# A change to a kernel

A Trainium2 kernel in raw Bass. Each change is traced through the code before it is run; then its result is given, and at the end why.

## The inputs

From the reference program:

~~~python
D_MODEL = 1024
BATCH = 1
SEQ = 256
DEPTH = 1
CHUNK = 64
D_MIX = D_MODEL
ATTN_HEADS = 8
ATTN_KV_HEADS = 2
HEAD_DIM = 64
ATTN_GROUP = ATTN_HEADS // ATTN_KV_HEADS
WINDOW = 128
WIN_CHUNKS = WINDOW // CHUNK
BAND = (WIN_CHUNKS + 1) * CHUNK
D_ATTN = ATTN_HEADS * HEAD_DIM
D_KV = ATTN_KV_HEADS * HEAD_DIM
POOL_WINDOWS = (2, 4, 8, 16)
POOL_GROUPS = len(POOL_WINDOWS)
D_POOL = D_MIX - D_ATTN
POOL_GROUP_DIM = D_POOL // POOL_GROUPS
D_IN = D_ATTN + 2 * D_KV + D_POOL
REL_BUCKETS = 32
REL_MAX_DIST = 128
PEER_KEYS = 128
PEER_EXPERTS = PEER_KEYS * PEER_KEYS
PEER_HEADS = 8
PEER_TOPK = 16
PEER_QDIM = 256
PEER_HALF = PEER_QDIM // 2
PEER_TOKEN_BLOCK = 128
EPS = 1e-6
NEG_INF = -1e30
N_HEADS = 8
HEAD_DIM_2 = D_MODEL // N_HEADS
ATTN_WIDTH = N_HEADS * HEAD_DIM_2
ROT_DIM = HEAD_DIM_2 // 4
ROPE_THETA = 500000.0
MOBA_BLOCK = 256
MOBA_TOPK = 3
Q_CHUNK = 32
LRU_WIDTH = D_MODEL
LRU_BLOCKS = 4
LRU_BLOCK_WIDTH = LRU_WIDTH // LRU_BLOCKS
CONV_WIDTH = 4
LRU_C = 8.0
def setup_inputs(seed=0):
    out = dict(first_inputs(seed))
    for name, value in second_inputs(seed + 1).items():
        if name != "x":
            out[name + "_2"] = value
    return out
def setup_inputs(seed=0):
    import zlib
    import numpy as np
    out = dict(_drawn_inputs(seed))
    spreads = {}
    factors = {'norm1_g': 3.441,
     'q_norm_g': 8.0,
     'k_norm_g': 8.0,
     'attn_sinks': 8.0,
     'pool_scale': 11.863,
     'norm2_g': 56.696,
     'b_rg_a_2': 64.0,
     'b_rg_i_2': 64.0,
     'rel_bias': 3.382,
     'attn_pre_norm_2': 6.232,
     'attn_post_norm_2': 32.027,
     'conv_b_2': 43.223,
     'mlp_pre_norm_2': 28.8,
     'mlp_post_norm_2': 33.855}
    for name, (base, spread) in spreads.items():
        noise = np.random.default_rng([zlib.crc32(name.encode()), seed]).standard_normal(out[name].shape)
        drawn = base * np.exp(spread * noise) if base else spread * noise
        out[name] = jnp.asarray(drawn.astype(out[name].dtype))
    for name, factor in factors.items():
        out[name] = (out[name] * factor).astype(out[name].dtype)
    return out
~~~

## The kernel

This version passes the check below. Parts that the changes do not touch are left out, as marked.

~~~python
import math
from contextlib import ExitStack
import numpy as np
import concourse.bass as bass
from concourse import mybir
F32 = mybir.dt.float32
F32R = mybir.dt.float32r
U32 = mybir.dt.uint32
ALU = mybir.AluOpType
ACT = mybir.ActivationFunctionType
AX = mybir.AxisListType.X
P = 128
SEQ = 256
NT = SEQ // P
D = 1024
NC_ = D // P
# ... lines 17 to 19 left out
HEADS = 8
# ... lines 21 to 28 left out
PH = 8
TOPK = 16
NKEYS = 128
SLOTS = NT * TOPK
TOPK_STAGES = 17
ROT = 32
HD2 = 128
RING = 4
SPLIT = 4
AHEAD = 3
# ... lines 39 to 47 stand in the diff
    a = ap.unsqueeze(axis)
# ... lines 49 to 54 stand in the diff
        def sb(name, shape, dt=F32):
            return ctx.enter_context(nc.sbuf_tensor(name, shape, dt))
        def sem(name):
            return ctx.enter_context(nc.semaphore(name))
        ps = ctx.enter_context(nc.psum_tensor("ps", [P, 8, 512], F32))
        def banks(b, n=1):
            return ps[:, b:b + n, :].rearrange("p b n -> p (b n)")
        ring = sb("ring", [P, RING, 1024])
        x = sb("x", [P, NT, D])
        xn = sb("xn", [P, NT, D])
        w_hl = sb("w_hl", [P, SPLIT, 2, 1024], F32R)
        xT = sb("xT", [P, 2, NC_, SEQ], F32R)
        with nc.sbuf_tensor("arena", [P, 16384], F32) as arena:
            pass
        sb("arena_lower", [P, 12288])
        yT = sb("yT", [P, 2, NC_, SEQ], F32R)
        arena2 = sb("arena2", [P, 6144])
        bias = sb("bias", [P, HEADS, SEQ])
        causal = sb("causal", [P, SEQ])
# ... lines 74 to 83 stand in the diff
        ssq = sb("ssq", [P, NT])
        root_spare = sb("root_spare", [P, 1])
        eps_col = sb("eps_col", [P, 1])
        root = sb("root", [P, NT])
        rinv = sb("rinv", [P, NT])
# ... lines 89 to 100 left out
        def view(buf, at, *dims):
            n = math.prod(dims)
            names = " ".join(f"d{i}" for i in range(len(dims)))
            return buf[:, at:at + n].rearrange(
                f"p ({names}) -> p {names}", **{f"d{i}": v for i, v in enumerate(dims)})
# ... lines 106 to 120 left out
        projT = view(arena, 0, 48, SEQ)
# ... lines 122 to 124 left out
        subk = view(arena2, 4096, 2 * PH, NKEYS)
        xc = view(arena2, 0, 8, SEQ)
        Rg = view(arena2, 2048, 8, SEQ)
# ... lines 128 to 136 stand in the diff
                return arena[:, 2560 + 512 * g:3072 + 512 * g]
            if g < 4:
                return arena[:, 2048 + 512 * g:2560 + 512 * g]
# ... lines 140 to 166 left out
        cols_ld, srow_ld, row_ld, cst_ld = map(sem, ("cols_ld", "srow_ld", "row_ld", "cst_ld"))
        rel_st, bias_ld, out_st = map(sem, ("rel_st", "bias_ld", "out_st"))
        w_ready = [sem(f"w_ready{i}") for i in range(RING)]
        w_used, w_hi, w_lo, rgw_ld = map(sem, ("w_used", "w_hi", "w_lo", "rgw_ld"))
        const_ready = sem("const_ready")
        spare_set = sem("spare_set")
        sq_done, root_done, inv_done = map(sem, ("sq_done", "root_done", "inv_done"))
# ... lines 174 to 177 left out
        rg_done, proj_evac, gated_evac = map(sem, ("rg_done", "proj_evac", "gated_evac"))
# ... lines 179 to 181 left out
        s_done, s_evac, mx_step, negm_done, exp_done, den_step, p_done = map(
            sem, ("s_done", "s_evac", "mx_step", "negm_done", "exp_done", "den_step", "p_done"))
        pT_done, pT_evac, pv_done, o_evac, oT_done, aT_done, aT_lo = map(
            sem, ("pT_done", "pT_evac", "pv_done", "o_evac", "oT_done", "aT_done", "aT_lo"))
        mix_added = sem("mix_added")
        spx, spa = sem("spx"), sem("spa")
        sc_done, sc_evac = sem("sc_done"), sem("sc_evac")
        tk = sem("tk")
        ex_done, gates_done = sem("ex_done"), sem("gates_done")
        uv_ready = [sem(f"uv_ready{i}") for i in range(GRING)]
        dots_done, gel_done, w_done, diag_made, v_used = map(
# ... lines 193 to 202 stand in the diff
            eng.sem_inc(passed[eng.engine], 1)
        passed = {nc.gpsimd.engine: sem("passed_pool"), nc.vector.engine: sem("passed_dve")}
        block = ctx.enter_context(nc.Block())
        @block.sync
        def _(sp_):
# ... lines 208 to 212 left out
            with sp_.Fori(0, groups) as j:
                for s in range(RING):
                    sp_.wait_ge(w_lo, j * RING + (s + 1))
                    sp_.dma_start(ring[:, s, :], A["weights"][RING * (j + 1) + s]).then_inc(w_ready[s], 16)
            for n in range(RING * (groups + 1), W_END):
                sp_.wait_ge(w_lo, n - RING + 1)
                sp_.dma_start(ring[:, n % RING, :], A["weights"][n]).then_inc(w_ready[n % RING], 16)
# ... lines 220 to 233 stand in the diff
                               pattern=[[-1, SEQ]], channel_multiplier=1).then_inc(const_ready, 1)
            def split_lo(n, i=None):
                if i is None:
                    pool.wait_ge(w_hi, n + 1)
                else:
                    hold(pool, w_hi, i * 8 + (n + 1))
                pool.tensor_tensor(w_hl[:, n % SPLIT, 1, :], ring[:, n % RING, :],
                                   w_hl[:, n % SPLIT, 0, :].bitcast(F32), ALU.subtract).then_inc(w_lo, 1)
# ... lines 242 to 253 left out
            for h in range(PH):
                pool.wait_ge(tk, (h + 1) * TOPK_STAGES)
# ... lines 256 to 272 stand in the diff
            act.dma_start(pool_w[:], A["pool_w"]).then_inc(srow_ld, 16)
            act.dma_start(subk[:], A["subkeys"]).then_inc(srow_ld, 16)
            def square_sum(t, src):
                act.activation(xn[:, t, :], src, ACT.Square, accum_out=ssq[:, t:t + 1]).then_inc(sq_done, 1)
# ... lines 277 to 283 stand in the diff
                def at(value, scale):
                    return value if i is None else i * scale + value
                act.wait_ge(w_ready[n % RING], at(16 * (n // RING + 1), step // RING * 16))
                if n >= SPLIT:
                    act.wait_ge(w_used, at(n - SPLIT + 1, step))
                act.activation(w_hl[:, n % SPLIT, 0, :], ring[:, n % RING, :], ACT.Identity).then_inc(w_hi, 1)
            def evac_xT(k, t, gain, chunks=range(NC_)):
                for c in chunks:
                    if c % 4 == 0:
                        act.wait_ge(tr_done, 4 * k + 2 * t + c // 4 + 1)
                    i = act.activation(xT[:, 0, c, t * P:(t + 1) * P],
                                       banks(2 * t, 2)[:, c * P:(c + 1) * P], ACT.Identity,
                                       scale=1.0 if gain is None else cols[:, gain + c:gain + c + 1])
                    if c % 4 == 3:
# ... lines 298 to 307 stand in the diff
            square_sum(0, x[:, 0, :])
            for t in range(NT):
                square_root(0, t)
# ... lines 311 to 358 left out
            def evac_probT(b):
                for g in range(6):
                    act.wait_ge(pT_done, 6 * b + g + 1)
                    act.copy(prob_group(b, g), banks(4 * b + g % 2)).then_inc(pT_evac, 1)
# ... lines 363 to 408 left out
            def pair_weights(h, p):
# ... lines 410 to 413 left out
                for m in (n, n + 1):
                    if m >= GRING:
                        act.wait_ge(v_used, m - GRING + 1)
                    act.activation(diag[:, m % GRING, :], ident[:], ACT.Identity,
                                   scale=wts[:, m:m + 1]).then_inc(diag_made, 1)
# ... lines 419 to 421 left out
            for h in range(PH):
                for p in range(SLOTS // 2):
# ... lines 424 to 499 stand in the diff
                for m in range(16):
                    if not isinstance(i, int):
                        split_hi(W_MLP + m + AHEAD, i, 16)
                    elif W_MLP + 16 * i + m + AHEAD < W_END:
                        split_hi(W_MLP + 16 * i + m + AHEAD)
                    if m < 8:
                        act.wait_ge(w_used, i * 16 + (W_MLP + m + 1))
                        act.activation(hid[:, m, :], banks((F_UP + m) % 2)[:, 0:SEQ], ACT.Relu).then_inc(proj_evac, 1)
# ... lines 508 to 518 stand in the diff
            act.wait_ge(out_st, 16 * NT)
# ... lines 520 to 528 stand in the diff
                                             in1=row_gain[:], op0=ALU.mult, op1=ALU.mult).then_inc(xn_done, 1)
                else:
                    dve.tensor_scalar(xn[:, t, :], x[:, t, :], rinv[:, t:t + 1], None,
                                      ALU.mult).then_inc(xn_done, 1)
            def split_lo(pair, c, src):
                return dve.tensor_tensor(pair[:, 1, c, :], src, pair[:, 0, c, :].bitcast(F32), ALU.subtract)
            def evac_xT(k, t, gain, chunks=range(NC_)):
# ... lines 536 to 599 left out
            for t in range(NT):
                dve.wait_ge(qk_scaled, 3 * (t + 1))
                q8 = qn[:, t, 0:4, :].rearrange("p j (k d) -> p (j k) d", d=HD)
                dve.tensor_tensor(q8, q8, bc(small_rows[:, 0:HD], 1, 8), ALU.mult).then_inc(qn_done, 1)
# ... lines 604 to 610 stand in the diff
                dve.wait_ge(pool_step, n + 1)
                dve.tensor_tensor(dst[:, n + 1:, lo:end], src[:, n + 1:, lo:end], src[:, n + 1:, lo - w:end - w],
                                  ALU.add).then_inc(pool_step, 1)
# ... lines 614 to 620 left out
                                  ALU.subtract).then_inc(pdiff_done, 1)
# ... lines 622 to 634 stand in the diff
                    n = 0
# ... lines 636 to 644 left out
                for t in range(NT):
                    dve.wait_ge(exp_done, 2 * b + t + 1)
                    if b == 0:
                        dve.tensor_tensor(den[:, t, :], den[:, t, :], esink[:, t, :], ALU.add).then_inc(den_step, 1)
                        dve.wait_ge(den_step, 2 * t + 1)
                    dve.reciprocal(rden[:, t, :], den[:, t, :]).then_inc(den_step, 1)
# ... lines 651 to 657 stand in the diff
                                  cols[:, C_PS + g:C_PS + g + 1], None, ALU.mult).then_inc(pool_evac, 1)
# ... lines 659 to 763 left out
            def add_experts(t):
                dve.wait_ge(v_used, PH * SLOTS - (NT - 1 - t) * TOPK)
                dve.tensor_tensor(x[:, t, :], x[:, t, :], banks(2 + 2 * t, 2), ALU.add).then_inc(x2_done, 1)
            topk(0)
            make_gates(0)
            for h in range(PH):
# ... lines 770 to 809 stand in the diff
            dve.tensor_tensor(a_sq, a_buf, a_buf, ALU.mult).then_inc(lru_step, 1)
# ... lines 811 to 819 left out
            for c in range(8):
# ... lines 821 to 827 stand in the diff
                c = slice(2 * n, 2 * n + 2)
                split_lo(yT, c, banks(b).rearrange("p (a b) -> p a b", a=2)).then_inc(aT_lo, 1)
            dve.wait_ge(hl_done, 1)
            dve.wait_ge(w_used, W_GATES + 16)
# ... lines 832 to 838 left out
            for m in range(8):
# ... lines 840 to 843 left out
                dve.tensor_tensor(projT[:, 32 + m, :], projT[:, 32 + m, :], projT[:, 40 + m, :],
                                  ALU.add).then_inc(merged_done, 1)
                dve.wait_ge(merged_done, 3 * m + 1)
# ... lines 847 to 862 stand in the diff
                evac_xT(3, t, C_MP)
            with dve.Fori(0, 4) as i:
                for m in range(8):
                    dve.wait_ge(proj_evac, i * 8 + (F_BA + m + 1))
                    dve.tensor_tensor(hid[:, m, :], hid[:, m, :], hid[:, m, :], ALU.mult).then_inc(hid_sq, 1)
                    dve.wait_ge(hid_sq, i * 16 + (2 * m + 1))
                    dve.tensor_copy(yT[:, 0, m, :], hid[:, m, :]).then_inc(hid_sq, 1)
# ... lines 870 to 876 stand in the diff
                pe.wait_ge(xn_done, 2 * k + t + 1)
                for c in range(NC_):
                    i = pe.transpose(banks(2 * t, 2)[:, c * P:(c + 1) * P],
                                     xn[:, t, c * P:(c + 1) * P], ident[:])
                    if c % 4 == 3:
                        i.then_inc(tr_done, 1)
            def weight(n, turn=None):
                pe.wait_ge(w_lo, n + 1 if turn is None else turn * 8 + (n + 1))
                return w_hl[:, n % SPLIT]
            def matmul3(dst, lhs, rhs, start, stop):
                pe.matmul(dst, lhs[0], rhs[0], start=start, stop=False)
                pe.matmul(dst, lhs[0], rhs[1], start=False, stop=False)
                return pe.matmul(dst, lhs[1], rhs[0], start=False, stop=stop)
            def parts(pair, *where):
                return [pair[(slice(None), k) + where] for k in range(2)]
            def product(f, n, rhs, wait, turn=None):
                w = weight(n, turn)
                wait()
                for c in range(NC_):
                    i = matmul3(banks(f % 2)[:, 0:SEQ], parts(w, slice(c * P, (c + 1) * P)), rhs(c),
                                c == 0, c == NC_ - 1)
                i.then_inc(w_used, 1)
            xTc = lambda c: parts(xT, c, slice(None))
            def fresh_xTc(k):
                def chunk(c):
                    if c % 2 == 0:
                        pe.wait_ge(xT_dve, 4 * k + 2 + c // 4 + 1)
                    return xTc(c)
                return chunk
            yTc = lambda c: parts(yT, c, slice(None))
            evacuated = lambda f, turn=None: (lambda: pe.wait_ge(
                proj_evac, f - 1 if turn is None else turn * 8 + (f - 1)))
            def row_product(n, lhs, first, last):
                w = weight(n)
                for t in range(NT):
                    for half in range(2):
# ... lines 913 to 920 stand in the diff
            pe.wait_ge(rel_cp, 1)
            for n in range(4):
                w = weight(W_Q + n)
# ... lines 924 to 1003 left out
            with pe.Fori(0, 2) as i:
# ... lines 1005 to 1016 left out
                for m in range(8):
                    product(F_PQ + m, W_PQ + m, fresh_xTc(1) if m == 0 else xTc, evacuated(F_PQ + m, i), i)
# ... lines 1019 to 1032 stand in the diff
                    pe.wait_ge(diag_made, n + 1)
                    for half in range(2):
                        j = pe.matmul(banks(2 + 2 * t + half), diag[:, n % GRING, :],
# ... lines 1036 to 1069 stand in the diff
                    f = F_RG + 8 * kind + m
                    g, jc = m // 2, m % 2
                    w = rg_w[:, 2 * kind + g // 2, :]
                    pe.wait_ge(proj_evac, f - 1)
                    for ic in range(2):
                        at = (g % 2 * 4 + ic * 2 + jc) * P
# ... lines 1076 to 1086 stand in the diff
            for n, b in enumerate((2, 3, 6, 7)):
                for h in (2 * n, 2 * n + 1):
# ... lines 1089 to 1098 left out
            for m in range(8):
                product(F_BA + m, W_BA + m, yTc,
                        evacuated(F_BA + m) if m < 2 else (lambda: pe.wait_ge(gated_evac, m - 1)))
# ... lines 1102 to 1110 stand in the diff
            for i in range(4):
                for m in range(8):
# ... lines 1113 to 1127 stand in the diff
    large = 8 + (np.log(np.maximum(n, 1).astype(np.float32) / np.float32(8)) / np.float32(math.log(16))
                 * np.float32(8)).astype(np.int32)
    return np.where(rel > 0, 16, 0) + np.where(n < 8, n, np.minimum(large, 15))
def feature_tiles(w):
    k, n = w.shape
    return w.reshape(k // P, P, n // P, P).transpose(2, 1, 0, 3).reshape(n // P, P, k)
def kernel(**inputs):
# ... lines 1135 to 1138 left out
    w2 = g["w_in_2"][0]
# ... lines 1140 to 1144 left out
    stream = [
        w_in[:, 0:512].reshape(4, 2, P, 512).transpose(0, 2, 1, 3).reshape(4, P, 1024),
        w_in[:, 512:768].reshape(2, 4, P, 256).transpose(0, 2, 1, 3).reshape(2, P, 1024),
# ... lines 1148 to 1155 stand in the diff
        feature_tiles(g["w_branch_lru_2"][0]),
        g["w_out_2"][0].reshape(8, P, D),
# ... lines 1158 to 1161 left out
    cols = [column("norm1_g"), column("pool_scale"), column("attn_pre_norm_2"), column("conv_w_2"),
            column("conv_b_2"), column("b_rg_a_2"), column("b_rg_i_2"), column("lru_lambda_2"),
            column("mlp_pre_norm_2")]
# ... lines 1165 to 1174 stand in the diff
        "x": g["x"][0].reshape(NT, P, D).transpose(1, 0, 2),
        "weights": np.concatenate(stream),
# ... lines 1177 to 1183 left out
        "pool_w": g["pool_w"][0].transpose(1, 0, 2),
# ... lines 1185 to 1193 stand in the diff
    nc = _bacc.Bacc("TRN2", target_bir_lowering=False, num_devices=1)
# ... lines 1195 to 1203 left out
~~~

## The check

Each version is built for the chip and then run in the instruction-level simulator with its race detector on. The run must end, and the outputs must be finite and agree with the reference within bounds. A version can fail by a data race, a semaphore race, a deadlock, NaN or inf, wrong values, a read of memory that it has not written, or a refusal by the build. The simulator fills memory that was never written with NaN and refuses most reads of bytes that still belong to an earlier tile.

## Change 1, to the kernel above

~~~diff
--- before.py
+++ after.py
@@ -39,9 +39,9 @@
 SPLIT_FIRST = 27
 GRING = 8
 W_Q, W_KV, W_P, W_OUT, W_PQ = 0, 4, 6, 10, 18
-W_QK2, W_XG2, W_V2, W_GATES = 34, 50, 66, 74
+W_X2, W_QK2, W_G2, W_V2, W_GATES = 34, 42, 58, 66, 74
 W_BA, W_BL, W_OUT2, W_MLP, W_END = 90, 98, 106, 114, 178
-F_P, F_PQ, F_QK2, F_XG2, F_RG, F_GATES = 0, 4, 20, 36, 52, 68
+F_P, F_PQ, F_X2, F_QK2, F_RG, F_G2, F_GATES = 0, 4, 20, 28, 44, 60, 68
 F_BA, F_BL, F_UP = 84, 92, 100
 C_N1, C_PS, C_AP, C_CW, C_CB, C_BA, C_BI, C_LAM, C_MP, C_END = 0, 8, 12, 20, 52, 60, 68, 76, 84, 92
 def bc(ap, axis, n):
@@ -49,6 +49,8 @@
     shape = list(a.shape)
     shape[axis] = n
     return a.broadcast_to(shape)
+def norm_at(r, t):
+    return 6 + 2 * t + (r - 3) if r in (3, 4) else 2 * r + t
 def build(nc, A, out):
     ctx = ExitStack()
     with ctx:
@@ -74,10 +76,8 @@
         prob = sb("prob", [P, 3072])
         row_gain = sb("row_gain", [P, D])
         ident = sb("ident", [P, P])
-        zeros = sb("zeros", [P, 512])
         cols = sb("cols", [P, C_END])
         small_rows = sb("small_rows", [P, 2 * HD + HEADS])
-        swap = sb("swap", [ROT, ROT])
         onehot = sb("onehot", [32, REL_N])
         rel_sb = sb("rel_sb", [32, HEADS])
         iota16 = sb("iota16", [P, TOPK])
@@ -128,9 +128,9 @@
         Ig = view(arena2, 4096, 8, SEQ)
         rope_cos = bias[0:ROT, 0, :]
         rope_sin = bias[0:ROT, 1, :]
-        rope_tmp = prob[0:ROT, 0:2048].rearrange("p (h s) -> p h s", h=8)
-        a_buf = projT[:, 0:8, :]
-        a_sq = projT[:, 16:24, :]
+        swapped = [projT[0:ROT, 16:24, :], prob[0:ROT, 0:2048].rearrange("p (h s) -> p h s", h=8)]
+        a_buf = projT[:, 16:24, :]
+        a_sq = view(arena, 12288, 8, SEQ)
         hid = projT[:, 0:8, :]
         def prob_group(b, g):
             if b == 0:
@@ -193,10 +193,11 @@
             sem, ("dots_done", "gel_done", "w_done", "diag_made", "v_used"))
         x2_done = sem("x2_done")
         v2_act, v2_dve = sem("v2_act"), sem("v2_dve")
-        swp_done, rope_step, rope_done = map(sem, ("swp_done", "rope_step", "rope_done"))
+        swap_ld = [sem(f"swap_ld{n}") for n in range(2)]
+        rope_step, rope_done, g_evac = map(sem, ("rope_step", "rope_done", "g_evac"))
         conv_step, a_done, th_done, lru_step, sqrt_done, hl_done, hid_sq = map(
             sem, ("conv_step", "a_done", "th_done", "lru_step", "sqrt_done", "hl_done", "hid_sq"))
-        gt_step, merged_done = sem("gt_step"), sem("merged_done")
+        gt_step, merged_done, sums_done = sem("gt_step"), sem("merged_done"), sem("sums_done")
         post_step, hid_done = map(sem, ("post_step", "hid_done"))
         def hold(eng, s, value):
             eng.wait_ge(s, value)
@@ -220,14 +221,13 @@
         @block.gpsimd
         def _(pool):
             pool.memset(ident[:], 0.0).then_inc(const_ready, 1)
-            pool.memset(zeros[:], 0.0).then_inc(const_ready, 1)
             pool.memset(causal[:], 0.0).then_inc(const_ready, 1)
             pool.memset(root_spare[:], 0.0).then_inc(spare_set, 1)
             pool.memset(eps_col[:], EPS).then_inc(spare_set, 1)
             pool.iota(iota16[:], [[1, TOPK]], base=0, channel_multiplier=0,
                       allow_small_or_imprecise_dtypes=True).then_inc(const_ready, 1)
             pool.memset(pp[:, :, 0:PAD], 0.0).then_inc(const_ready, 1)
-            pool.wait_ge(const_ready, 5)
+            pool.wait_ge(const_ready, 4)
             pool.affine_select(out=ident[:], in_=ident[:], compare_op=ALU.not_equal, fill=1.0, base=0,
                                pattern=[[-1, P]], channel_multiplier=1).then_inc(const_ready, 1)
             pool.affine_select(out=causal[:], in_=causal[:], compare_op=ALU.is_ge, fill=NEG, base=P,
@@ -256,17 +256,20 @@
                 for c in range(SLOTS):
                     gather(h, c)
                     n = SPLIT_FIRST + c - 1
-                    if h == 0 and SPLIT_FIRST <= n < W_QK2:
+                    if h == 0 and SPLIT_FIRST <= n < W_X2:
                         split_lo(n)
-            with pool.Fori(0, (W_END - W_QK2) // 8) as i:
-                for n in range(W_QK2, W_QK2 + 8):
+                    if h == 1 and c % 4 == 0 and c < 4 * AHEAD:
+                        split_lo(W_X2 + c // 4)
+            for n in range(W_X2 + AHEAD, W_X2 + 8):
+                split_lo(n)
+            with pool.Fori(0, (W_END - W_X2) // 8 - 1) as i:
+                for n in range(W_X2 + 8, W_X2 + 16):
                     split_lo(n, i)
         @block.scalar
         def _(act):
             act.dma_start(cols[:], A["cols"]).then_inc(cols_ld, 16)
             act.dma_start(onehot[:], A["onehot"]).then_inc(cst_ld, 16)
             act.dma_start(rel_sb[:], A["rel_bias"]).then_inc(cst_ld, 16)
-            act.dma_start(swap[:], A["swap"]).then_inc(cst_ld, 16)
             act.dma_start(small_rows[:], A["small_rows"].broadcast_to([P, 2 * HD + HEADS])).then_inc(srow_ld, 16)
             act.dma_start(row_gain[:], A["norm2_g"].broadcast_to([P, D])).then_inc(row_ld, 16)
             act.dma_start(inv_cnt.rearrange("p a b -> p (a b)"), A["inv_cnt"].broadcast_to([P, 4 * SEQ])).then_inc(srow_ld, 16)
@@ -277,7 +280,7 @@
             def load_root_table():
                 act.activation(root_spare[:], root_spare[:], ACT.Sqrt)
             def square_root(r, t):
-                act.wait_ge(sq_done, 2 * r + t + 1 if r else 2)
+                act.wait_ge(sq_done, norm_at(r, t) + 1 if r else 2)
                 act.activation(root[:, t:t + 1], ssq[:, t:t + 1], ACT.Sqrt, bias=eps_col[:],
                                scale=1.0 / D).then_inc(root_done, 1)
             def split_hi(n, i=None, step=8):
@@ -298,10 +301,6 @@
                         i.then_inc(xT_act, 1)
             def evac_proj(f, dst, func=ACT.Identity, bias=0.0):
                 return act.activation(dst, banks(f % 2)[:, 0:SEQ], func, bias=bias)
-            def loop_evac(f0, n0, i, m, dst, func=ACT.Identity):
-                split_hi(n0 + m + AHEAD, i)
-                act.wait_ge(w_used, i * 8 + (n0 + m + 1))
-                act.activation(dst, banks((f0 + m) % 2)[:, 0:SEQ], func).then_inc(proj_evac, 1)
             act.wait_ge(spare_set, 2)
             load_root_table()
             act.wait_ge(x_ld[0], 16)
@@ -424,76 +423,101 @@
                     pair_weights(h, p)
                     if h < PH - 1 and p == 11:
                         gate_exps(h + 1)
-                    if h == PH - 1 and p == 12:
+                    if h == PH - 1 and p == 0:
+                        act.wait_ge(tk, PH * TOPK_STAGES)
+                        act.dma_start(rope_cos, A["rope_cos"]).then_inc(cst_ld, 16)
+                        act.dma_start(rope_sin, A["rope_sin"]).then_inc(cst_ld, 16)
+                        act.dma_start(row_gain[:], A["attn_post"].broadcast_to([P, D])).then_inc(row_ld, 16)
+                    if h == PH - 1 and p == 10:
                         x2_square(0)
+                        square_root(2, 0)
+                    if h == PH - 1 and p in (13, 14):
+                        evac_xT(2, 0, C_AP, range(4 * (p - 13), 4 * (p - 12)))
             load_root_table()
             x2_square(1)
-            for t in range(NT):
-                square_root(2, t)
+            square_root(2, 1)
             act.dma_start(rg_w, A["rg_weights"]).then_inc(rgw_ld, 16)
-            act.dma_start(rope_cos, A["rope_cos"]).then_inc(cst_ld, 16)
-            act.dma_start(rope_sin, A["rope_sin"]).then_inc(cst_ld, 16)
-            act.dma_start(row_gain[:], A["attn_post"].broadcast_to([P, D])).then_inc(row_ld, 16)
-            for t in range(NT):
-                evac_xT(2, t, C_AP)
-            with act.Fori(0, 2) as i:
-                for m in range(8):
-                    loop_evac(F_QK2, W_QK2, i, m, projT[:, bass.ds(i * 8 + m, 1), :].rearrange("p a b -> p (a b)"))
+            evac_xT(2, 1, C_AP)
+            for m in range(8):
+                split_hi(W_X2 + m + AHEAD)
+                act.wait_ge(w_used, W_X2 + m + 1)
+                act.activation(xc[:, m, :], banks((F_X2 + m) % 2)[:, 0:SEQ], ACT.Identity,
+                               scale=cols[:, C_CW + 24 + m:C_CW + 25 + m],
+                               bias=cols[:, C_CB + m:C_CB + m + 1]).then_inc(proj_evac, 1)
+            def swap_rows(n):
+                act.wait_ge(proj_evac, F_QK2 + 8 * n + 8)
+                half = ROT // 2
+                for lo in range(2):
+                    act.dma_start(swapped[n][lo * half:(lo + 1) * half],
+                                  projT[(1 - lo) * half:(2 - lo) * half, 8 * n:8 * n + 8, :]).then_inc(swap_ld[n], 16)
             for m in range(16):
-                split_hi(W_XG2 + m + AHEAD)
-                act.wait_ge(w_used, W_XG2 + m + 1)
-                evac_proj(F_XG2 + m, projT[:, 16 + m, :],
-                          ACT.Identity if m < 8 else ACT.Gelu_apprx_tanh).then_inc(proj_evac, 1)
+                split_hi(W_QK2 + m + AHEAD)
+                if m == 8:
+                    swap_rows(0)
+                act.wait_ge(w_used, W_QK2 + m + 1)
+                evac_proj(F_QK2 + m, projT[:, m, :]).then_inc(proj_evac, 1)
+            swap_rows(1)
             for f in range(16):
                 dst, col = (Rg, C_BA) if f < 8 else (Ig, C_BI)
                 act.wait_ge(rg_done, f + 1)
                 evac_proj(F_RG + f, dst[:, f % 8, :], ACT.Sigmoid,
                           cols[:, col + f % 8:col + f % 8 + 1]).then_inc(proj_evac, 1)
-            exponentials(1, W_V2 + AHEAD)
-            split_hi(W_V2 + AHEAD + 2)
+            split_hi(W_G2 + AHEAD)
             act.wait_ge(proj_evac, F_RG + 16)
+            act.wait_ge(rope_done, 1)
             for c in range(8):
                 act.activation(a_buf[:, c, :], Rg[:, c, :], ACT.Exp, scale=s8[:, c:c + 1]).then_inc(a_done, 1)
-                if c == 5:
-                    split_hi(W_V2 + AHEAD + 3)
+                if c % 4 == 3:
+                    split_hi(W_G2 + AHEAD + 1 + c // 4)
             for c in range(8):
                 act.wait_ge(a_done, c + 1)
                 act.activation(Rg[:, c, :], Rg[:, c, :], ACT.Tanh, scale=s8n[:, c:c + 1]).then_inc(th_done, 1)
-                if c == 3:
-                    split_hi(W_V2 + AHEAD + 4)
-            for n in range(W_V2 + AHEAD + 5, W_GATES + AHEAD):
+                if c % 4 == 3:
+                    split_hi(W_G2 + AHEAD + 3 + c // 4)
+            for n in range(W_G2 + AHEAD + 5, W_V2 + AHEAD):
+                split_hi(n)
+            exponentials(1, W_V2 + AHEAD)
+            for n in range(W_V2 + AHEAD + 2, W_GATES + AHEAD):
                 split_hi(n)
             act.wait_ge(w_used, W_V2 + 8)
             act.copy(v2[:, 0, :], banks(4, 2)).then_inc(v2_act, 1)
+            act.wait_ge(g_evac, 8)
+            act.activation(projT[:, 24:32, :], projT[:, 24:32, :], ACT.Gelu_apprx_tanh).then_inc(proj_evac, 8)
             def gate_evacs(first):
                 for m in range(first, first + 8):
                     split_hi(W_GATES + m + AHEAD)
                     act.wait_ge(w_used, W_GATES + m + 1)
                     evac_proj(F_GATES + m, projT[:, 32 + m, :], ACT.Sigmoid).then_inc(proj_evac, 1)
             gate_evacs(0)
+            evac_probT(1)
             act.wait_ge(lru_step, 2)
             act.activation(Rg[:].rearrange("p a b -> p (a b)"), Rg[:].rearrange("p a b -> p (a b)"),
                            ACT.Sqrt).then_inc(sqrt_done, 1)
-            evac_probT(1)
             for n, b in enumerate((2, 3, 6, 7)):
                 act.wait_ge(pv_done, 2 + n + 1)
                 act.activation(yT[:, 0, 2 * n:2 * n + 2, :].rearrange("p a b -> p (a b)"), banks(b),
                                ACT.Identity).then_inc(aT_done, 1)
             gate_evacs(8)
-            for n in range(W_BA + AHEAD, W_MLP + AHEAD):
+            for n in range(W_BA + AHEAD, W_OUT2 + 8):
                 split_hi(n)
             load_root_table()
-            act.wait_ge(w_used, W_OUT2 + 8)
-            square_sum(0, banks(4, 2))
-            square_sum(1, banks(6, 2))
-            for t in range(NT):
-                square_root(3, t)
-            for t in range(NT):
+            def sums_square(n, t, last):
+                if t == 0:
+                    act.wait_ge(sums_done, n + 1)
+                else:
+                    act.wait_ge(w_used, last)
+                square_sum(t, banks(4 + 2 * t, 2))
+                square_root(3 + 2 * n, t)
+            for t in range(NT):
+                sums_square(0, t, W_OUT2 + 8)
+                if t == 0:
+                    split_hi(W_MLP)
                 act.wait_ge(post_step, 2 * t + 2)
                 act.activation(xn[:, t, :], x[:, t, :], ACT.Square, accum_out=ssq[:, t:t + 1]).then_inc(sq_done, 1)
+                square_root(4, t)
             act.dma_start(row_gain[:], A["mlp_post"].broadcast_to([P, D])).then_inc(row_ld, 16)
-            for t in range(NT):
-                square_root(4, t)
+            for n in range(W_MLP + 1, W_MLP + AHEAD):
+                split_hi(n)
             for t in range(NT):
                 evac_xT(3, t, C_MP)
             def mlp_turn(i):
@@ -508,11 +532,9 @@
             with act.Fori(0, 3) as i:
                 mlp_turn(i)
             mlp_turn(3)
-            act.wait_ge(w_used, W_END)
-            square_sum(0, banks(4, 2))
-            square_sum(1, banks(6, 2))
-            for t in range(NT):
-                square_root(5, t)
+            load_root_table()
+            for t in range(NT):
+                sums_square(1, t, W_END)
             for t in range(NT):
                 act.wait_ge(post_step, 4 + 2 * t + 2)
                 act.dma_start(out[t], x[:, t, :]).then_inc(out_st, 16)
@@ -520,9 +542,9 @@
         @block.vector
         def _(dve):
             def rstd(r, t):
-                dve.wait_ge(root_done, 2 * r + t + 1)
+                dve.wait_ge(root_done, norm_at(r, t) + 1)
                 dve.reciprocal(rinv[:, t:t + 1], root[:, t:t + 1]).then_inc(inv_done, 1)
-                dve.wait_ge(inv_done, 2 * r + t + 1)
+                dve.wait_ge(inv_done, norm_at(r, t) + 1)
             def normalised(t, with_gain=False):
                 if with_gain:
                     dve.scalar_tensor_tensor(out=xn[:, t, :], in0=x[:, t, :], scalar=rinv[:, t:t + 1],
@@ -604,7 +626,7 @@
                 k2 = qn[:, t, 4, :].rearrange("p (k d) -> p k d", d=HD)
                 dve.tensor_tensor(k2, k2, bc(small_rows[:, HD:2 * HD], 1, 2), ALU.mult).then_inc(qn_done, 1)
             dve.wait_ge(proj_evac, 4)
-            dve.wait_ge(const_ready, 5)
+            dve.wait_ge(const_ready, 4)
             end = PAD + SEQ
             dve.tensor_tensor(sumA[:, :, 1:end], pp[:, :, 1:end], pp[:, :, 0:end - 1], ALU.add).then_inc(pool_step, 1)
             for n, (lo, w, src, dst) in enumerate(((3, 2, sumA, sumB), (7, 4, sumB, sumA), (15, 8, sumA, sumB))):
@@ -622,13 +644,15 @@
             def prob_view(t):
                 k = P * (t + 1)
                 return prob[:, 1024 * t:1024 * t + HEADS * k].rearrange("p (h k) -> p h k", h=HEADS)
-            def softmax(b, scale, add):
+            def softmax(b, scale, add, after_scores=()):
                 for t in range(NT):
                     k = P * (t + 1)
                     src = banks(2 if t == 0 else 4, 2 * (t + 1)).rearrange("p (h k) -> p h k", h=HEADS)
                     dve.wait_ge(s_done, 2 * b + t + 1)
                     dve.scalar_tensor_tensor(out=prob_view(t), in0=src, scalar=scale, in1=add(SEQ - k),
                                              op0=ALU.mult, op1=ALU.add).then_inc(s_evac, 1)
+                for m in after_scores:
+                    g_out(m)
                 for t in range(NT):
                     dve.wait_ge(s_evac, 2 * b + t + 1)
                     dve.tensor_reduce(mx[:, t, :], prob_view(t), AX, ALU.max).then_inc(mx_step, 1)
@@ -651,7 +675,7 @@
                     dve.wait_ge(den_step, 2 * t + 2 if b == 0 else 4 + t + 1)
                     dve.tensor_tensor(prob_view(t), prob_view(t), bc(rden[:, t, :], 2, P * (t + 1)),
                                       ALU.mult).then_inc(p_done, 1)
-            dve.wait_ge(const_ready, 8)
+            dve.wait_ge(const_ready, 7)
             for g in range(4):
                 dve.wait_ge(pool_mm, g // 2 * 2 + 2)
                 dve.tensor_scalar(yT[:, 0, 4 + g, :], banks(g // 2)[:, g % 2 * SEQ:(g % 2 + 1) * SEQ],
@@ -770,40 +794,43 @@
                 for p in range(SLOTS // 2):
                     expert_dots(h, p)
                     pair_weights(h, p)
+                    if h == PH - 1 and p == 9:
+                        add_experts(0)
                     if h == PH - 1 and p == 11:
-                        add_experts(0)
+                        rstd(2, 0)
+                        normalised(0)
+                    if h == PH - 1 and p in (13, 14):
+                        evac_xT(2, 0, C_AP, range(4 * (p - 13), 4 * (p - 12)))
                 if h < PH - 1:
                     make_gates(h + 1)
             add_experts(1)
-            for t in range(NT):
-                rstd(2, t)
-                normalised(t)
-            for t in range(NT):
-                evac_xT(2, t, C_AP)
-            dve.wait_ge(cst_ld, 80)
+            rstd(2, 1)
+            normalised(1)
+            evac_xT(2, 1, C_AP)
+            for m in range(8):
+                for back in (1, 2, 3):
+                    if back == 1:
+                        dve.wait_ge(proj_evac, F_X2 + m + 1)
+                    else:
+                        dve.wait_ge(conv_step, 3 * m + back - 1)
+                    dve.scalar_tensor_tensor(out=xc[:, m, back:], in0=banks((F_X2 + m) % 2)[:, 0:SEQ - back],
+                                             scalar=cols[:, C_CW + 8 * (3 - back) + m:C_CW + 8 * (3 - back) + m + 1],
+                                             in1=xc[:, m, back:], op0=ALU.mult, op1=ALU.add).then_inc(conv_step, 1)
+            dve.wait_ge(cst_ld, 64)
             for n in range(2):
                 rows = projT[0:ROT, 8 * n:8 * n + 8, :]
-                if n:
-                    dve.wait_ge(rope_done, n)
-                dve.wait_ge(swp_done, n + 1)
-                dve.tensor_tensor(rope_tmp, banks(4, 4)[0:ROT].rearrange("p (h s) -> p h s", h=8),
-                                  bc(rope_sin, 1, 8), ALU.mult).then_inc(rope_step, 1)
+                dve.wait_ge(swap_ld[n], 32)
+                dve.tensor_tensor(swapped[n], swapped[n], bc(rope_sin, 1, 8), ALU.mult).then_inc(rope_step, 1)
                 dve.tensor_tensor(rows, rows, bc(rope_cos, 1, 8), ALU.mult).then_inc(rope_step, 1)
                 dve.wait_ge(rope_step, 2 * n + 2)
-                dve.tensor_tensor(rows, rows, rope_tmp, ALU.add).then_inc(rope_done, 1)
+                dve.tensor_tensor(rows, rows, swapped[n], ALU.add).then_inc(rope_done, 1)
             dve.wait_ge(rope_done, 2)
-            dve.wait_ge(proj_evac, F_XG2 + 8)
-            for c in range(8):
-                dve.tensor_scalar(xc[:, c, :], projT[:, 16 + c, :], cols[:, C_CW + 24 + c:C_CW + 25 + c],
-                                  cols[:, C_CB + c:C_CB + c + 1], ALU.mult, ALU.add).then_inc(conv_step, 1)
-            for j in (2, 1, 0):
-                back = 3 - j
-                for c in range(8):
-                    dve.wait_ge(conv_step, 8 * back - 7 + c)
-                    dve.scalar_tensor_tensor(out=xc[:, c, back:], in0=projT[:, 16 + c, 0:SEQ - back],
-                                             scalar=cols[:, C_CW + 8 * j + c:C_CW + 8 * j + c + 1],
-                                             in1=xc[:, c, back:], op0=ALU.mult, op1=ALU.add).then_inc(conv_step, 1)
-            softmax(1, HD2 ** -0.5, lambda off: bc(causal[:, off:], 1, HEADS))
+            def g_out(m):
+                dve.wait_ge(w_used, W_G2 + m + 1)
+                dve.tensor_copy(projT[:, 24 + m, :], banks((F_G2 + m) % 2)[:, 0:SEQ]).then_inc(g_evac, 1)
+            for m in range(6):
+                g_out(m)
+            softmax(1, HD2 ** -0.5, lambda off: bc(causal[:, off:], 1, HEADS), (6, 7))
             dve.wait_ge(w_used, W_V2 + 8)
             dve.tensor_copy(v2[:, 1, :], banks(6, 2)).then_inc(v2_dve, 1)
             dve.wait_ge(a_done, 8)
@@ -821,7 +848,7 @@
                 dve.tensor_tensor_scan(xc[:, c, :], a_buf[:, c, :], Ig[:, c, :], 0.0, ALU.mult,
                                        ALU.add).then_inc(lru_step, 1)
             dve.wait_ge(lru_step, 12)
-            dve.wait_ge(proj_evac, F_XG2 + 16)
+            dve.wait_ge(proj_evac, F_G2 + 8)
             dve.tensor_tensor(xc[:], xc[:], projT[:, 24:32, :], ALU.mult).then_inc(hl_done, 1)
             for n, b in enumerate((2, 3, 6, 7)):
                 dve.wait_ge(aT_done, 2 + n + 1)
@@ -847,16 +874,15 @@
                 dve.tensor_copy(yT[:, 0, m, :], projT[:, 32 + m, :]).then_inc(merged_done, 1)
                 dve.wait_ge(merged_done, 3 * m + 2)
                 split_lo(yT, m, projT[:, 32 + m, :]).then_inc(merged_done, 1)
-            def post_norm(r, n):
-                for t in range(NT):
-                    rstd(r, t)
-                    dve.scalar_tensor_tensor(out=xn[:, t, :], in0=banks(4 + 2 * t, 2), scalar=rinv[:, t:t + 1],
-                                             in1=row_gain[:], op0=ALU.mult, op1=ALU.mult).then_inc(post_step, 1)
-                    dve.wait_ge(post_step, 4 * n + 2 * t + 1)
-                    dve.tensor_tensor(x[:, t, :], x[:, t, :], xn[:, t, :], ALU.add).then_inc(post_step, 1)
+            def post_norm(r, n, t):
+                rstd(r, t)
+                dve.scalar_tensor_tensor(out=xn[:, t, :], in0=banks(4 + 2 * t, 2), scalar=rinv[:, t:t + 1],
+                                         in1=row_gain[:], op0=ALU.mult, op1=ALU.mult).then_inc(post_step, 1)
+                dve.wait_ge(post_step, 4 * n + 2 * t + 1)
+                dve.tensor_tensor(x[:, t, :], x[:, t, :], xn[:, t, :], ALU.add).then_inc(post_step, 1)
             dve.wait_ge(row_ld, 32)
-            post_norm(3, 0)
-            for t in range(NT):
+            for t in range(NT):
+                post_norm(3, 0, t)
                 rstd(4, t)
                 normalised(t)
             for t in range(NT):
@@ -870,7 +896,8 @@
                     dve.wait_ge(hid_sq, i * 16 + (2 * m + 2))
                     split_lo(yT, m, hid[:, m, :]).then_inc(hid_done, 1)
             dve.wait_ge(row_ld, 48)
-            post_norm(5, 1)
+            for t in range(NT):
+                post_norm(5, 1, t)
         @block.tensor
         def _(pe):
             def transposes(k, t):
@@ -913,8 +940,21 @@
                         i = matmul3(banks(4 + 2 * t + half), lhs(t), parts(w, slice(half * 512, (half + 1) * 512)),
                                     first, last)
                 i.then_inc(w_used, 1)
-            pe.wait_ge(const_ready, 7)
-            pe.wait_ge(cst_ld, 48)
+            def row_products_by_tile(weights, lhs):
+                for t in range(NT):
+                    for n, (w_at, chunk) in enumerate(weights):
+                        w = weight(w_at)
+                        if t == 0:
+                            lhs(chunk, None)
+                        for half in range(2):
+                            i = matmul3(banks(4 + 2 * t + half), lhs(chunk, t),
+                                        parts(w, slice(half * 512, (half + 1) * 512)), False, n == len(weights) - 1)
+                        if t == 1:
+                            i.then_inc(w_used, 1)
+                    if t == 0:
+                        i.then_inc(sums_done, 1)
+            pe.wait_ge(const_ready, 6)
+            pe.wait_ge(cst_ld, 32)
             pe.matmul(banks(7)[0:HEADS, 0:REL_N], rel_sb[:], onehot[:], start=True, stop=True).then_inc(rel_mm, 1)
             for t in range(NT):
                 transposes(0, t)
@@ -1019,14 +1059,6 @@
                     if m:
                         key_scores(m - 1)
                 key_scores(7)
-            def open_sums(b):
-                for n in range(4):
-                    j = pe.matmul(banks(b + n), zeros[:, 0:P], zeros[:], start=True, stop=False)
-                return j
-            def close_sums(b, count=4):
-                for n in range(count):
-                    j = pe.matmul(banks(b + n), zeros[:, 0:P], zeros[:], start=False, stop=True)
-                return j
             for h in range(PH):
                 for c in range(SLOTS):
                     n, t = h * SLOTS + c, c // TOPK
@@ -1036,34 +1068,18 @@
                                       uv_ring[:, n % GRING, D + half * 512:D + (half + 1) * 512],
                                       start=(h == 0 and c % TOPK == 0), stop=(h == PH - 1 and c % TOPK == TOPK - 1))
                     j.then_inc(v_used, 1)
-            for t in range(NT):
-                transposes(2, t)
-            with pe.Fori(0, 2) as i:
-                for m in range(8):
-                    product(F_QK2 + m, W_QK2 + m, fresh_xTc(2) if m == 0 else xTc, evacuated(F_QK2 + m, i), i)
-            def swapped_rows(n):
-                pe.wait_ge(proj_evac, F_QK2 + 8 * n + 8)
-                if n:
-                    pe.wait_ge(rope_step, 1)
-                for hp in range(4):
-                    i = pe.matmul(banks(4 + hp)[0:ROT], swap[:],
-                                  projT[0:ROT, 8 * n + 2 * hp:8 * n + 2 * hp + 2, :].rearrange("p a b -> p (a b)"),
-                                  start=True, stop=True)
-                i.then_inc(swp_done, 1)
-            swapped_rows(0)
-            for n in range(2):
-                for m in range(8):
-                    product(F_XG2 + 8 * n + m, W_XG2 + 8 * n + m, xTc, evacuated(F_XG2 + 8 * n + m))
-                if n == 0:
-                    swapped_rows(1)
-            pe.wait_ge(rope_done, 2)
-            for t in range(NT):
-                k = P * (t + 1)
-                for h in range(HEADS):
-                    i = pe.matmul(banks(2 if t == 0 else 4, 2 * (t + 1))[:, h * k:(h + 1) * k],
-                                  projT[:, h, t * P:(t + 1) * P], projT[:, 8 + h, 0:k], start=True, stop=True)
-                i.then_inc(s_done, 1)
-            pe.wait_ge(conv_step, 32)
+                    if n == PH * SLOTS - 7:
+                        transposes(2, 0)
+            transposes(2, 1)
+            for m in range(8):
+                f = F_X2 + m
+                product(f, W_X2 + m, fresh_xTc(2) if m == 0 else xTc,
+                        evacuated(f) if m < 2 else (lambda: pe.wait_ge(conv_step, 3 * (m - 1))))
+            for m in range(16):
+                f = F_QK2 + m
+                product(f, W_QK2 + m, xTc,
+                        evacuated(f) if m >= 2 else (lambda: pe.wait_ge(conv_step, 3 * (8 + m - 1))))
+            pe.wait_ge(conv_step, 24)
             pe.wait_ge(rgw_ld, 16)
             for kind in range(2):
                 for m in range(8):
@@ -1076,11 +1092,26 @@
                         i = pe.matmul(banks(f % 2)[:, 0:SEQ], w[:, at:at + P], xc[:, 2 * g + ic, :],
                                       start=(ic == 0), stop=(ic == 1))
                     i.then_inc(rg_done, 1)
+            def g_product(m):
+                product(F_G2 + m, W_G2 + m, xTc,
+                        evacuated(F_G2 + m) if m < 2 else (lambda: pe.wait_ge(g_evac, m - 1)))
+            for m in range(6):
+                g_product(m)
+            pe.wait_ge(rope_done, 2)
+            for t in range(NT):
+                k = P * (t + 1)
+                for h in range(HEADS):
+                    i = pe.matmul(banks(2 if t == 0 else 4, 2 * (t + 1))[:, h * k:(h + 1) * k],
+                                  projT[:, h, t * P:(t + 1) * P], projT[:, 8 + h, 0:k], start=True, stop=True)
+                i.then_inc(s_done, 1)
+            for m in range(6, 8):
+                g_product(m)
             pe.wait_ge(s_evac, 4)
             for c in range(NC_):
                 row_product(W_V2 + c, lambda t: parts(xT, c, slice(t * P, (t + 1) * P)), c == 0, c == 7)
             for m in range(8):
-                product(F_GATES + m, W_GATES + m, xTc, evacuated(F_GATES + m))
+                product(F_GATES + m, W_GATES + m, xTc,
+                        evacuated(F_GATES + m) if m >= 2 else (lambda: pe.wait_ge(g_evac, 6 + m + 1)))
             pe.wait_ge(v2_act, 1)
             pe.wait_ge(v2_dve, 1)
             prob_transposes(1)
@@ -1102,9 +1133,15 @@
             pe.wait_ge(hl_done, 3)
             for m in range(8):
                 product(F_BL + m, W_BL + m, xTc, lambda: pe.wait_ge(gated_evac, 8 + m - 1))
-            for c in range(NC_):
+            for c in range(4):
                 pe.wait_ge(merged_done, 3 * c + 3)
-                row_product(W_OUT2 + c, lambda t: parts(yT, c, slice(t * P, (t + 1) * P)), c == 0, c == 7)
+                row_product(W_OUT2 + c, lambda t: parts(yT, c, slice(t * P, (t + 1) * P)), c == 0, False)
+            def merged_rows(c, t):
+                if t is None:
+                    pe.wait_ge(merged_done, 3 * c + 3)
+                    return None
+                return parts(yT, c, slice(t * P, (t + 1) * P))
+            row_products_by_tile([(W_OUT2 + c, c) for c in range(4, 8)], merged_rows)
             for t in range(NT):
                 transposes(3, t)
             pe.wait_ge(gated_evac, 16)
@@ -1113,15 +1150,21 @@
                     turn = W_MLP + 16 * i
                     product(F_UP + m, turn + m, fresh_xTc(3) if i == 0 and m == 0 else xTc,
                             lambda: pe.wait_ge(proj_evac, 8 * i + F_UP + m - 17))
-                for m in range(8):
+                for m in range(8 if i < 3 else 4):
                     w = weight(turn + 8 + m)
                     pe.wait_ge(hid_done, 8 * i + m + 1)
                     for t in range(NT):
                         for half in range(2):
                             j = matmul3(banks(4 + 2 * t + half), parts(yT, m, slice(t * P, (t + 1) * P)),
                                         parts(w, slice(half * 512, (half + 1) * 512)),
-                                        i == 0 and m == 0, i == 3 and m == 7)
+                                        i == 0 and m == 0, False)
                     j.then_inc(w_used, 1)
+            def hidden_rows(m, t):
+                if t is None:
+                    pe.wait_ge(hid_done, 8 * 3 + m + 1)
+                    return None
+                return parts(yT, m, slice(t * P, (t + 1) * P))
+            row_products_by_tile([(W_END - 8 + m, m) for m in range(4, 8)], hidden_rows)
 def t5_buckets():
     rel = REL_LO + np.arange(REL_N)
     n = np.abs(rel)
@@ -1148,8 +1191,9 @@
         feature_tiles(w_in[:, 768:1280]),
         g["w_out"][0].reshape(8, P, D)[[4, 5, 6, 7, 0, 1, 2, 3]],
         feature_tiles(g["peer_wq"][0]),
+        feature_tiles(w2[:, 3072:4096]),
         feature_tiles(w2[:, 0:2048]),
-        feature_tiles(w2[:, 3072:5120]),
+        feature_tiles(w2[:, 4096:5120]),
         w2[:, 2048:3072].reshape(8, P, D),
         feature_tiles(w2[:, 5120:7168]),
         feature_tiles(g["w_branch_attn_2"][0]),
@@ -1165,10 +1209,6 @@
     inv_freq = (np.float32(500000.0) ** (-np.arange(0, ROT, 2, dtype=np.float32) / np.float32(ROT))).astype(np.float32)
     angle = (np.arange(SEQ, dtype=np.float32)[None] * inv_freq[:, None]).astype(np.float32).astype(np.float64)
     angle = np.concatenate([angle, angle])
-    swap = np.zeros((ROT, ROT), np.float32)
-    for r in range(ROT // 2):
-        swap[r + ROT // 2, r] = -1.0
-        swap[r, r + ROT // 2] = 1.0
     onehot = (np.arange(32)[:, None] == t5_buckets()[None]).astype(np.float32)
     inv_cnt = np.stack([1.0 / np.minimum(np.arange(SEQ) + 1, w) for w in POOL_WINDOWS])
     arrays = {
@@ -1185,9 +1225,8 @@
         "subkeys": g["peer_subkeys"][0].reshape(2 * PH, NKEYS, P).transpose(2, 0, 1),
         "peer_uv": np.concatenate([g["peer_u"][0], g["peer_v"][0]], axis=1),
         "onehot": onehot,
-        "swap": swap,
         "rope_cos": np.cos(angle).astype(np.float32),
-        "rope_sin": np.sin(angle).astype(np.float32),
+        "rope_sin": np.concatenate([-np.sin(angle[:ROT // 2]), np.sin(angle[ROT // 2:])]).astype(np.float32),
         "inv_cnt": inv_cnt.astype(np.float32).reshape(1, -1),
     }
     assert arrays["weights"].shape[0] == W_END
~~~

### Trace

1. Hunks in order.
 - Constants: the stream becomes X2, QK2, G2, V2; F_ indices renumber; `norm_at` is new.
 - Allocations: `zeros` and `swap` go; `swapped`, `a_buf` (projT 16:24) and `a_sq` (arena 12288) move. Semaphores `swap_ld`, `g_evac`, `sums_done` are added.
 - Pool: one memset fewer; the split_lo schedule changes.
 - ACT: early norm 2 for tile 0, conv tap in the evacuation, swap DMAs, one Gelu with an increment of 8, `sums_square`.
 - DVE: conv from PSUM, rope by DMA, `g_out`, interleaved post-norms.
 - PE: `row_products_by_tile`, early transposes(2,0), reordered products.
 - Host: stream order and signed rope_sin.

2. Constants. X2 34..41, QK2 42..57, G2 58..65, V2 66..73, GATES 74. The host order is w2 3072:4096, 0:2048, 4096:5120, 2048:3072, which matches. proj_evac stands at 20 before X2, 28 after, 44 after QK2, 60 after RG, 68 after Gelu's `then_inc(proj_evac, 8)`, 84 after gates. All F_ values agree. `norm_at` gives 4,5 for r=2; (3,0)=6, (4,0)=7, (3,1)=8, (4,1)=9; 10,11 for r=5.

3. const_ready loses one increment, and the printed waits drop by one: 5 to 4, 7 to 6, 8 to 7. cst_ld: onehot and rel_bias make 32, rope makes 64; both waits match. The rope DMAs are issued in head 7, long after PE's wait for 32.

4. Pool splits. Head 0 covers 27..33, head 1 (c = 0, 4, 8) covers 34..36, then 37..41, then 17 trips of 8 from 42 reach 177. In the PQ phase ACT's lookahead ends at W_PQ+15+3 = 36, so w_hi 35..37 does not wait for any gather to finish.

5. ACT split order: X2 gives 37..44, QK2 45..60, then 61, 62, 63, 64, 65, 66..68, exponentials two (69, 70), 71..76, gates 77..92, 93..113, 114, 115..116. Contiguous. Could 68 hang? It needs w_used 65, hence g_product(6), which needs g_evac 5 and the scores issued. DVE gives g_out 0..5 before softmax, after rope, whose swap DMAs ACT issued earlier. No cycle. Exponentials need negm after g_out(7); g_product(7) needs g_evac 6 and weight 65, already split.

6. Early norm 2. add_experts(0) at p=9 waits v_used 256-16 = 240, which needs diagonals through p=7; those need nothing later from DVE. ACT squares at p=10 and sets root_done 5; DVE takes it at p=11. PE transposes after n=249, whose diagonal comes from p=12; ACT evacuates at p=13. Does ACT at p=13 wait for PE, which waits for ACT? PE needs diag_made 250 and xn_done 5, both already given. Transposes use banks 0,1 while sums use 2..5. transposes(2,1) overwrites banks 2,3 only after xn_done 6, hence after add_experts(0).

7. Rope tables land in `bias` at head 7. The wait `tk >= PH * TOPK_STAGES` puts them after top-k; other users of `bias` in the expert phase lie in left-out lines.

8. Conv. ACT writes xc[m] with tap 24+m and bias, then DVE waits proj_evac 20+m+1 and adds back = 1,2,3 with conv_step 3m+1 and 3m+2 between. m=0 starts at 0; m=7 ends at 24. PE's X2 m=2 waits conv_step 3, so bank 0 is free; QK2 m=0,1 wait 21 and 24 for banks 0 and 1. QK2 m=2 waits proj_evac 29, its own bank's first evacuation. One PSUM tensor input per DVE instruction is legal.

9. Swap. Waits are proj_evac 36 and 44; two 16-partition DMAs add 32 to `swap_ld[n]`, and DVE waits for all 32, as the Trainium skill's DMA page requires for landed data. DVE overwrites `rows` only after that, so the DMA's read is closed. Row r<16 gets -sin times row r+16; r>=16 gets +sin times r-16: the same as the old swap matrix.

10. `a_buf` overlaps swapped[0]. ACT waits rope_done 1, the last read of swapped[0], before Exp writes. `a_sq`: arena_lower is 12288 floats and yT follows it, so a_sq appears to alias yT[:,0]. ACT next writes yT only after lru_step 2. The old code used the same count before Sqrt; the step between is left out, but square then combine fits two increments. Does evac_probT(1), now before that wait, touch either? Groups 0..3 lie at 2048..4096, projT rows 8..15, the keys already consumed by scores. Groups 4 and 5 are left out.

11. G2. Products m=0,1 wait proj_evac 59 and 60 for the last gate banks; m>=2 wait g_evac m-1. DVE copies to projT 24+m. Gelu waits g_evac 8, and DVE's product waits proj_evac 68. GATES m=0,1 wait g_evac 7 and 8, m=2 waits 69. Is an increment of 8 on an activation legal? The Trainium skill's overview says compute semaphores increment by 1, but no printed builder line refuses another value; this stays a small risk. Only ACT increments proj_evac, so no other increment can meet these waits.

12. Scores fill banks 2..7 after rope_done 2; V2 rows wait s_evac 4. Bank owners do not clash. Removed open_sums and close_sums have no printed caller.

13. `row_products_by_tile`: four weights stay resident in four slots. W_OUT2+7 needs w_used W_OUT2+4, given by chunk 3 before the tile loop. Tile 0 finishes with sums_done 1; ACT reads banks 4,5 while PE writes 6,7, different banks, which the PSUM page allows. split_hi(W_MLP) needs 111, released by tile 1's first chunk. In the last MLP turn, weight 177 needs w_used 174, released by m=3. sums_done 2 serves the final norm.

14. Post-norms. ACT: square (3,0) at sq_done 7, root 7; DVE adds, post_step 2; ACT squares x, root 8; DVE normalises tile 0. Tile 1 gives 9, 10, then r=5 gives 11, 12. xn and ssq reuse is ordered through root_done and post_step. MLP rows first write banks 4..7 after hid_done, which follows DVE's last read.

15. Forecast: counts, banks and slots all agree, and no certain fault appears. The riskiest access is a_sq over yT, closed by ACT's `wait_ge(lru_step, 2)`; residual doubt lies in the increment of 8 and the left-out prob groups. A pass is expected.

Verdict before the run: it passes the check (chance of passing: 80 in 100).

### Result

The version passed the check.

## Why change 1 passed

A near version failed with a data race:

~~~text
RaceCondition: Single-core race (core 0)
READ(arena) without proper synchronization with prior op WRITE(yT) which is Activation instruction #723, but this READ is only synchronized with Activation instructions through #722.
Prior Instruction I-2840 : ACT Activation wait:S[pv_done]>=3 out=[dt.float32r@yT_set:[[4096, 128], [1, 512]]] in=[dt.float32@ps_set+1024:[[4096, 128], [1, 512]], 0, 1, 0] func=ActivationFunctionType.Identity  update:S[aT_done]++1
[cut]
~~~

From that version to this one (the hunks that bear on the fault; 5 others are left out):

~~~diff
--- before.py
+++ after.py
@@ -128,6 +130,6 @@
         rope_sin = bias[0:ROT, 1, :]
         swapped = [projT[0:ROT, 16:24, :], prob[0:ROT, 0:2048].rearrange("p (h s) -> p h s", h=8)]
-        a_buf = view(arena, 12288, 8, SEQ)
-        a_sq = projT[:, 16:24, :]
+        a_buf = projT[:, 16:24, :]
+        a_sq = view(arena, 12288, 8, SEQ)
         hid = projT[:, 0:8, :]
         def prob_group(b, g):
@@ -463,4 +465,5 @@
             split_hi(W_G2 + AHEAD)
             act.wait_ge(proj_evac, F_RG + 16)
+            act.wait_ge(rope_done, 1)
             for c in range(8):
                 act.activation(a_buf[:, c, :], Rg[:, c, :], ACT.Exp, scale=s8[:, c:c + 1]).then_inc(a_done, 1)
~~~

The place most easily broken is the alias of `arena` offset 12288 with `yT`, since `arena_lower` holds 12288 floats and `yT` is allocated next. The near version had `a_buf` there. `a_buf` is read by the scan `dve.tensor_tensor_scan(xc[:, c, :], a_buf[:, c, :], ...)`, which follows the square in DVE's order (the lines between, with any wait on the Sqrt, are left out), while ACT's copy into `yT[:, 0, ...]` comes after the Sqrt and waits only `pv_done`. The message shows this: a read of `arena` unordered with ACT #723, an Identity into `yT` from PSUM at +1024 (bank 2). The scan is the likely reader, as the message does not name it.

The version run puts the shorter-lived `a_sq` in that place: `a_sq = view(arena, 12288, 8, SEQ)`. ACT's `act.wait_ge(lru_step, 2)` stands before its writes to `yT`, so the square and the step that consumes it are done (that second step is left out). `a_buf` moves to `projT[:, 16:24, :]`, which overlaps `swapped[0]`; the added `act.wait_ge(rope_done, 1)` orders Exp after the rope's last read there. The rule, that accesses of two engines to shared bytes, one of them a write, must be ordered (here by a semaphore), comes from the message and the code.

On a chip. No chip run of this version is shown, and a pass in the simulator leaves that open.

The trace in hindsight. The forecast was right; step 10 decided it, closing both the `yT` alias and the `swapped[0]` overlap. Step 14's "Tile 1 gives 9, 10" fits `norm_at`: (3,1)=8 and (4,1)=9, so waits of 9 and 10. Step 2's counts recount correctly, as do step 5's lookahead and step 13's w_used thresholds.

Step 13's "sums_done 2 serves the final norm" holds for t=0; for t=1 `act.wait_ge(w_used, last)` serves, which the step leaves unsaid. The pass settles the increment of 8 in step 11 for the build and simulator only. Steps 7 and 10 rested on left-out lines: other users of `bias`, prob groups 4 and 5, and the step after the square.

To carry over. When buffers are swapped between aliased regions, list each region's last reader and check that the other alias's first writer waits for it, for both regions.
